# A change to a kernel

A Trainium2 kernel in Tile. Each change is traced through the code before it is run; then its result is given, and at the end why.

## The inputs

From the reference program:

~~~python
D_MODEL = 1024
BATCH = 1
SEQ = 256
DEPTH = 1
N_META = 16
BLOCK_Q = 128
EPS = 1e-6
MLA_HEADS = 8
MLA_Q_RANK = 256
MLA_KV_RANK = 256
MLA_NOPE_DIM = 64
MLA_ROPE_DIM = 32
MLA_V_DIM = 64
MLA_QK_DIM = MLA_NOPE_DIM + MLA_ROPE_DIM
ROPE_THETA = 10000.0
DIFF_HEADS = 4
DIFF_HEAD_DIM = 64
DIFF_V_DIM = 2 * DIFF_HEAD_DIM
DIFF_QK_WIDTH = DIFF_HEADS * 2 * DIFF_HEAD_DIM
DIFF_V_WIDTH = DIFF_HEADS * DIFF_V_DIM
NUM_BUCKETS = 32
MAX_DISTANCE = 128
_S1 = MLA_Q_RANK
_S2 = _S1 + MLA_KV_RANK
_S3 = _S2 + MLA_ROPE_DIM
_S4 = _S3 + DIFF_QK_WIDTH
_S5 = _S4 + DIFF_QK_WIDTH
IN_WIDTH = _S5 + DIFF_V_WIDTH
IN_SPLITS = (_S1, _S2, _S3, _S4, _S5)
MIX_WIDTH = MLA_HEADS * MLA_V_DIM + DIFF_V_WIDTH
PEER_HEADS = 8
PEER_N_KEYS = 128
PEER_N_EXPERTS = PEER_N_KEYS * PEER_N_KEYS
PEER_TOPK = 16
PEER_QUERY_DIM = 256
PEER_SUBKEY_DIM = PEER_QUERY_DIM // 2
PEER_CHUNK = 128
MEM_LEN = 256
HEAD_DIM = 64
CONV_CH = D_MODEL // 4
MOBA_WIDTH = D_MODEL // 2
GLA_WIDTH = D_MODEL // 4
def setup_inputs(seed=0):
    out = dict(first_inputs(seed))
    for name, value in second_inputs(seed + 1).items():
        if name != "x":
            out[name + "_2"] = value
    return out
def setup_inputs(seed=0):
    import zlib
    import numpy as np
    out = dict(_drawn_inputs(seed))
    spreads = {}
    factors = {'mla_q_norm': 5.27,
     'mla_kv_norm': 4.521,
     'mla_qk_norm_q': 5.222,
     'mla_qk_norm_k': 5.171,
     'sc_conv_b_2': 6.914,
     'gla_b_gate_2': 8.0,
     'gla_norm_g_2': 4.787,
     'norm_xattn_g_2': 8.0,
     'norm_mem_g_2': 8.0,
     'ffn_conv_b_2': 27.752,
     'norm_ffn_g_2': 8.0}
    for name, (base, spread) in spreads.items():
        noise = np.random.default_rng([zlib.crc32(name.encode()), seed]).standard_normal(out[name].shape)
        drawn = base * np.exp(spread * noise) if base else spread * noise
        out[name] = __import__('jax').numpy.asarray(drawn.astype(out[name].dtype))
    for name, factor in factors.items():
        out[name] = (out[name] * factor).astype(out[name].dtype)
    return out
~~~

## The kernel

This version passes the check below. Parts that the changes do not touch are left out, as marked.

~~~python
import math
from contextlib import ExitStack
import numpy as np
import concourse.bass as bass
import concourse.tile as tile
from concourse import mybir
F32 = mybir.dt.float32
F32R = mybir.dt.float32r
F16 = mybir.dt.float16
U32 = mybir.dt.uint32
AF = mybir.ActivationFunctionType
OP = mybir.AluOpType
AX = mybir.AxisListType
TABLED = (AF.Exp, AF.Sqrt, AF.Gelu, AF.Silu, AF.Ln)
EPS = 1e-6
P = 128
NM = 16
T = 256
S = NM + T
D = 1024
KD = D // P
NEG = -1e30
FF = 2752
NF = 22
WHOLE = P * (NF - 1)
NSLOT = 90
WARM = 24
ORDER = "K C b C dk C dk k k k dk dk k v b k v q k v q dk dk dq q dq q dq dk dk dq q q dq m dq m m dq m V m m V m V m L V D D D D a a a a"
FEEDS = {"C": ("cq", (0, 1)), "dk": ("dk", (0, 1, 2, 3)), "dq": ("dq", (0, 1, 2, 3)), "k": ("ukn", (0,)), "v": ("uv", (0,)),
# ... lines 30 to 33 left out
BIAS = [30, 0, -60, -200]
MAKERS = {"ckv": "dd", "kr": "a", "cq": "aa", "dk": "aaaa", "dq": "daaa", "ukn": "a", "uv": "a", "uq": "da", "dv": "ddaa",
          "woa": "aaaa", "wob": "aaaa", "xk": "aa", "glr": "a", "gk": "a", "gq": "a", "mk": "aaaa", "mq": "aaaa",
          "mv": "aaaa", "gv": "aa", "go": "da", "cc": "aa", "ch": "aa", "cb": "aa", "wob2": "aaaa", "woa2": "aaaa",
          "xq": "aa", "xv": "aa", "xo": "da", "ua": "a", "ug": "a", "um": "a", "dn": "a"}
AREA = {"s1": 16384, "s2": 6656, "s3": 6656}
def _plan():
    g = []
    def add(name, n, first=0):
        g.extend((name, i) for i in range(first, first + n))
    def steps(order):
        seen = {}
        for t in order.split():
            name, at = FEEDS.get(t, (t, ()))
            if seen.get(t, 0) in at:
                add(name, 1, at.index(seen.get(t, 0)))
            seen[t] = seen.get(t, 0) + 1
# ... lines 51 to 66 left out
def _ffn():
    g = []
    for f in range(NF - 1):
        g += [("ua", f), ("ug", f)]
        if f == 1:
            g.append(("um", NF - 1))
        if f == 5:
            g.append(("dn", NF - 1))
        if f > 1:
            g.append(("dn", f - 2))
    return g + [("dn", NF - 3), ("dn", NF - 2)]
FFN = _ffn()
PLAN = _plan()
def _stat(w):
    k, m = w.shape
    b = w.reshape(k // P, P, m // P, P).transpose(2, 0, 1, 3).reshape(-1, 8, P, P)
    return b.transpose(0, 2, 1, 3)
def _mov(w):
    k, n = w.shape
    j = 1024 // n
    return w.reshape(k // (P * j), j, P, n).transpose(0, 2, 1, 3)
_SWAP = np.concatenate([np.arange(16, 32), np.arange(0, 16)])
def _pad_cols(w, n):
    return np.concatenate([w, np.zeros((w.shape[0], n - w.shape[1]), w.dtype)], 1)
def _units(i):
# ... lines 92 to 105 left out
    dn = i["ffn_w_down_2"][0]
    dn = np.concatenate([dn, np.zeros((NF * P - FF, D), dn.dtype)], 0)
    c = np.ascontiguousarray
    return {
# ... lines 110 to 114 left out
        "wq": _stat(i["peer_w_query"][0]),
        "u": i["peer_u"][0].reshape(P, P, KD, P).transpose(0, 3, 2, 1),
        "v": i["peer_v"][0].reshape(P, P, KD, P),
        "mk": _stat(w2[:, 1280:1792]), "mq": _stat(w2[:, 768:1280]), "mv": _mov(w2[:, 1792:2304]),
        "gq": _stat(w2[:, 2304:2432]), "gk": _stat(w2[:, 2432:2560]), "gv": _mov(w2[:, 2560:2816]),
# ... lines 120 to 122 left out
        "ua": _stat(up[:, :WHOLE]), "ug": _stat(up[:, FF:FF + WHOLE]),
        "um": [None] * (NF - 1) + [_stat(np.concatenate([up[:, WHOLE:FF], up[:, FF + WHOLE:]], 1))[0]],
        "dn": dn.reshape(NF, P, KD, P),
    }
def _cols(v):
    return np.ascontiguousarray(np.reshape(v, (-1, P)).T)
def _vec_list(i):
    def pad(v):
        return np.concatenate([v, np.zeros(P - v.size, v.dtype)])[:, None]
    def halves(v):
        v = np.asarray(v).reshape(-1, 2, FF)
        z = np.zeros((v.shape[0], 2, NF * P - FF), v.dtype)
        z[:, 0] = v[:, 1, WHOLE:]
        return np.concatenate([_cols(np.concatenate([v, z], 2)[a]) for a in range(v.shape[0])], 1)
# ... lines 137 to 160 left out
VEC = {}
_o = 0
for _n, _w in (("attn", 8), ("ffn", 8), ("qn", 2), ("kvn", 2), ("gqn", 1), ("gkn", 1), ("gqr", 1), ("gkr", 1),
               ("dqn", 1), ("dkn", 1), ("subln", 1), ("lamq", 2), ("lamk", 2), ("relb", 4), ("mem", 8), ("mix", 8),
               ("xat", 8), ("ffn2", 8), ("fin", 8), ("scw", 6), ("scb", 2), ("gb", 1), ("gng", 1), ("wg", P),
               ("fcw", 6 * NF), ("fcb", 2 * NF)):
    VEC[_n] = (_o, _w)
    _o += _w
NVEC = _o
def _bucket(d):
    n = np.maximum(d, 0)
    nf = np.maximum(n, 1).astype(np.float32)
    large = 16 + (np.log(nf / np.float32(16)) / np.float32(math.log(8.0)) * np.float32(16)).astype(np.int32)
    return np.where(n < 16, n, np.minimum(large, 31))
NR = 400
def _consts():
# ... lines 177 to 186 left out
    c["iota"] = np.tile(p.astype(f), (P, 1))
# ... lines 188 to 201 left out
    e["far"] = np.tile(np.where(d >= 0, 0.0, NEG).astype(f), (P, 1))
# ... lines 203 to 205 left out
CST, EAR = {}, {}
# ... lines 207 to 211 left out
NEAR = sum(n for _, n in EAR.values())
def _feat(x):
    return np.ascontiguousarray(x.T.reshape(KD, P, -1).transpose(1, 0, 2))
def pack(i):
    u = _units(i)
# ... lines 217 to 221 left out
    return {
# ... lines 223 to 228 left out
        "ear": np.concatenate(list(e.values()) + [np.tile(np.reshape(i["final_norm_g_2"], (1, D)), (P, 1))], 1),
# ... lines 230 to 232 left out
    def __init__(self, t, view, box, shape, chain, dt):
        self.t, self.view, self.box, self.shape, self.chain, self.dt = t, view, box, tuple(shape), chain, dt
    def _of(self, view):
        off = view.__array_interface__["data"][0] - self.t.base
        p0, f0 = divmod(off, self.t.free)
        f1 = f0 + 1 + sum((n - 1) * s for n, s in zip(view.shape[1:], view.strides[1:]))
        return (p0, p0 + view.shape[0], f0, f1)
    def __getitem__(self, idx):
        if self.view is not None:
            v = self.view[idx]
            return _Ref(self.t, v, self._of(v), v.shape, self.chain + (("i", idx),), self.dt)
        s = np.broadcast_to(np.zeros(1, np.int8), self.shape)[idx].shape
        return _Ref(self.t, None, self.box, s, self.chain + (("i", idx),), self.dt)
    def bitcast(self, dt):
        return _Ref(self.t, self.view, self.box, self.shape, self.chain + (("b", dt),), dt)
    def to_broadcast(self, shape):
        return _Ref(self.t, None, self.box, shape, self.chain + (("t", tuple(shape)),), self.dt)
    def rearrange(self, pattern, shape, **kw):
        return _Ref(self.t, None, self.box, shape, self.chain + (("r", pattern, kw),), self.dt)
    def via(self, fn, shape):
        return _Ref(self.t, None, self.box, shape, self.chain + (("f", fn),), self.dt)
# ... lines 254 to 269 left out
    def __init__(self, shape, dt, tag, name):
        keep = np.empty(shape, np.int8)
        self.keep, self.tag, self.name = keep, tag, name
        self.base = keep.__array_interface__["data"][0]
        self.free = int(np.prod(shape[1:]))
        self.tile, self.uses, self.log, self.seq, self.last = None, 0, [], None, None
        self.held = {}
        _Ref.__init__(self, self, keep, (0, shape[0], 0, self.free), shape, (), dt)
# ... lines 278 to 280 left out
TICK, FILL = 10240.0 / 3, 3060.0
AHEAD, PART = 80, 1.0
SINGLE = ("max", "max_index", "match_replace", "reduce_sum", "reduce_max", "tensor_reduce", "reciprocal", "memset")
EARLY = {}
LAG = {"pe": 0.0, "v": 125.0, "s": 143.0, "g": 130.0, "q": 0.0}
CROSS = {"pe": 200.0, "v": 145.0, "s": 150.0, "g": 200.0, "q": 200.0}
class _Engine:
    def __init__(self, flow, name):
        self._flow, self._name = flow, name
    def __getattr__(self, meth):
        return lambda *a, **k: self._flow.op(self._name, meth, a, k)
class Flow:
    def __init__(self, tc, nc):
        self.tc, self.nc = tc, nc
        self.ops, self.tags, self.order = [], {}, {}
        self.bias, self.window, self.psum, self.hold = 0, 60, (), ()
        for n in ("pe", "v", "s", "g", "q"):
            setattr(self, n, _Engine(self, n))
        self.real = {"pe": nc.tensor, "v": nc.vector, "s": nc.scalar, "g": nc.gpsimd, "q": nc.sync}
    def tag(self, tag, pool, bufs):
        self.tags[tag] = (pool, bufs)
        self.order[tag] = []
    def tile(self, shape, dt, tag, name=None):
        t = _Tile(shape, dt, tag, name or tag)
        return t
    def op(self, eng, meth, args, kw):
        o = _Op()
        o.eng, o.meth, o.args, o.kw = eng, meth, args, kw
        o.n = len(self.ops)
        o.prio = o.n + self.bias
        outs = [kw["out"] if "out" in kw else args[0]]
        if kw.get("accum_out") is not None:
# ... lines 313 to 338 left out
    def _track(self, o, a, write, deps):
        p0, p1, f0, f1 = a.box
        keep = []
        for e in a.t.log:
            (b0, b1, g0, g1), w, m = e
            if (write or w) and b0 < p1 and p0 < b1 and g0 < f1 and f0 < g1:
                if m != o.n:
                    deps.add(m)
# ... lines 347 to 351 left out
    def _cost(self, o):
        def free(a):
            return int(np.prod(a.shape[1:]))
# ... lines 355 to 367 left out
        if o.eng == "pe":
# ... lines 369 to 371 left out
            else:
                rhs = args[2]
                m = free(rhs)
                if rhs.dt == F32:
                    o.cost = max(220.0, 4 * m / 2.4 + 5.0)
                    if m < P or rhs.shape[0] < 32:
                        o.cost = 360.0 if rhs.shape[0] < 32 else 250.0
                else:
# ... lines 380 to 382 left out
        elif o.eng == "v":
# ... lines 384 to 393 left out
            tensors = sum(isinstance(a, _Ref) and free(a) > 1 for a in refs) - 1
            o.both = not ps and (tensors > 1 or f < 1) and o.meth not in SINGLE
            if o.meth in ("max", "max_index", "match_replace", "tensor_reduce", "reduce_max", "reduce_sum"):
                src = kw.get("in_", kw.get("in_values", args[1] if len(args) > 1 else None))
# ... lines 398 to 407 left out
    def schedule(self):
# ... lines 409 to 432 left out
        def outrun(o, c):
            for u, (prio, at) in soon[o.eng].items():
                if prio + AHEAD < c[0] and now < at < now + PART * o.cost and fits(ops[u]):
                    return True
            return False
# ... lines 438 to 440 left out
        def fits(o):
            need = {}
            for t in o.tiles:
                for e, end in t.held.items():
                    if e != o.eng and end > now:
                        return False
                if id(t) not in alive:
                    k = need.get(t.tag, 0)
                    if t.seq != nxt[t.tag] + k or busy[t.tag] + k >= self.tags[t.tag][1]:
                        return False
                    need[t.tag] = k + 1
            return True
# ... lines 453 to 455 left out
        while done < len(ops):
            progress = False
            for e in self.real:
                if clock[e] > now or not ready[e]:
                    continue
                aside, pick, best = [], None, None
                tries = 0
                while ready[e] and tries < 400:
                    c = heapq.heappop(ready[e])
                    tries += 1
                    o = ops[c[1]]
                    if not fits(o) or o.cost > 250.0 and e != "q" and outrun(o, c) or o.both and shared["g"] > now:
                        aside.append(c)
                        continue
# ... lines 470 to 563 left out
    def emit(self):
        def real(a):
            return a.real() if isinstance(a, _Ref) else a
        order = self.schedule()
        left = {}
        with self.tc.manual_schedule():
            for o in order:
                for t in o.tiles:
                    if t.tile is None:
                        pool, bufs = self.tags[t.tag]
                        t.tile = pool.tile(list(t.keep.shape), t.dt, name=t.name, tag=t.tag, bufs=bufs)
                f = getattr(self.real[o.eng], o.meth)
                f(*[real(a) for a in o.args], **{k: real(a) for k, a in o.kw.items()})
def build(tc, A, O):
    with ExitStack() as ctx:
        _build(tc, tc.nc, ctx, A, O)
def _build(tc, nc, ctx, A, O):
    fl = Flow(tc, nc)
    PE, V, SC, G, Q = fl.pe, fl.v, fl.s, fl.g, fl.q
    def pool(name, **kw):
        return ctx.enter_context(tc.tile_pool(name=name, bufs=1, **kw))
# ... lines 585 to 590 left out
    fl.psum = ("d", "g", "s", "p")
    fl.tag("dram", dr, 1)
    def one(shape, dt, name):
        fl.tag(name, sb, 1)
        return fl.tile(shape, dt, name)
    vec = one([P, NVEC], F32, "vec")
    cst = one([P, A["cst"].shape[1]], F32, "cst")
    eps = one([P, 2], F32, "eps")
    h1 = one([P, KD, T], F32, "h1")
    ahl = one([P, 2, KD, T], F32R, "ahl")
    ah, al = ahl[:, 0], ahl[:, 1]
    for tag in ("s1", "s2", "s3"):
        fl.tag(tag, sb, 1)
    def area(tag, dt=F32):
        t = fl.tile([P, AREA[tag]], dt, tag)
        at = [0]
        def reg(*dims, back=None):
            n = int(np.prod(dims))
            off = at[0] if back is None else back
            assert off + n <= AREA[tag], (tag, off, dims)
            if back is None:
                at[0] += n
            a = t[:, off:off + n]
            return Grid(a, dims) if len(dims) == 2 else a
        reg.at, reg.tile = at, t
        return reg
    class Grid:
        def __init__(self, flat, dims):
            self.flat, self.dims = flat, dims
# ... lines 620 to 632 left out
    def v_(name, j=0, n=1, rows=slice(None)):
        o = VEC[name][0] + j
        return vec[rows, o:o + n]
    def c_(name, rows=slice(None)):
        o, n = CST[name]
        return cst[rows, o:o + n]
    ident = c_("ident")
    def sm(n=8):
        return fl.tile([P, 32], F32, "sm")[:, :n]
    def bank(tag, name=None):
        return fl.tile([P, 512], F32, tag, name)
    state = {"i": 0}
    def unit(name, hi=None, lo=None):
# ... lines 646 to 648 left out
        by = {"a": "sv", "b": "sg", "c": "vg", "d": "vv"}[by[PLAN[i][1] % len(by)]]
        hi, lo = hi or by[0], lo or by[1]
        state["i"] = i + 1
        early = EARLY.get(name, 0)
        fl.bias -= early
        raw = fl.tile([P, 8, P], F32, "raw")
        Q.dma_start(raw, A["st"][i])
        wh = fl.tile([P, 8, P], F32R, "wh")
        wl = fl.tile([P, 8, P], F32R, "wl")
# ... lines 658 to 661 left out
        (V if lo == "v" else G).tensor_sub(wl, raw, wh.bitcast(F32))
        fl.bias += early
        return wh, wl
    def mm3(out, lh, ll, rh, rl, start, stop, **kw):
        PE.matmul(out, lh, rh, start=start, stop=False, **kw)
        PE.matmul(out, lh, rl, start=False, stop=False, **kw)
        PE.matmul(out, ll, rh, start=False, stop=stop, **kw)
    def stat8(o, w, xh, xl, cols, late=False):
        wh, wl = w
        if late:
            for k in range(8):
                PE.matmul(o, wh[:, k], xh[:, k, cols], start=k == 0, stop=False)
            for k in range(8):
                PE.matmul(o, wh[:, k], xl[:, k, cols], start=False, stop=False)
            for k in range(8):
                PE.matmul(o, wl[:, k], xh[:, k, cols], start=False, stop=k == 7)
            return
        for k in range(8):
            mm3(o, wh[:, k], wl[:, k], xh[:, k, cols], xl[:, k, cols], k == 0, k == 7)
    def wide8(o, w, xhl):
        wh, wl = w
        for k in range(8):
            PE.matmul(o.rearrange("p (a b) -> p a b", (P, 2, T), a=2), wh[:, k], xhl[:, :, k], start=k == 0, stop=False,
                      skip_group_check=True)
            PE.matmul(o[:, T:], wl[:, k], xhl[:, 0, k], start=False, stop=k == 7, skip_group_check=True)
    def dense(name, xh, xl, cols, n, tag="d", w=None, late=False):
        o = bank(tag, name)[:, :n]
        stat8(o, w or unit(name), xh, xl, cols, late)
        return o
    def split(src, hi, lo):
        o = SC.activation(hi, src, AF.Copy)
        V.tensor_sub(lo, src, hi.bitcast(F32))
        return o
    def inv_sqrt(out, acc, scale, e):
        o = SC.activation(out, acc, AF.Sqrt, scale=scale, bias=e)
        V.reciprocal(out, out)
        return o
    def mov(w, n):
        return [a.rearrange("p (k a) c -> p k (a c)", (P, 1024 // n, n), k=1024 // n) for a in w]
    TT = [slice(0, P), slice(P, 2 * P)]
    ALL, XS = slice(0, S), slice(NM, S)
    VC = [slice(0, P), slice(NM, NM + P), slice(NM + P, S)]
    E1, E96 = eps[:, 0:1], eps[:, 1:2]
    KT = [(0, NM), (NM, NM + P), (NM + P, S)]
    QT = [(0, P), (P, 2 * P)]
    def square(src, n, scale=1.0):
        q = fl.tile([P, S], F32, "t")[:, :n]
        SC.activation(q, src, AF.Square, scale=scale)
        return q
    def spread(r, c0, cs, toks, wide=False, tag="g"):
        o = bank(tag)
        for c, (lo, hi) in enumerate(toks):
            n, j = hi - lo, c0 + cs * c
            a = r[:n, j:j + P] if wide else r[:n, j:j + 1].to_broadcast([n, P])
            PE.transpose(o[:, lo:hi], a, c_("ident", slice(0, n))[:, :n])
        return o
    def total(o, sqs, vc):
        for c, sl in enumerate(vc):
            for j, q in enumerate(sqs):
                PE.matmul(o[:, c:c + 1], q[:, sl], c_("one"), start=j == 0, stop=j == len(sqs) - 1)
    def squares(x, n, parts, step, early=None):
        acc = None
        for k in range(0, parts, step):
            q = fl.tile([P, 2 * S], F32, "u")[:, :step * n]
            SC.activation(q.rearrange("p (a b) -> p a b", (P, step, n), a=step), x[:, k:k + step], AF.Square)
            if k + step >= parts and early is not None:
                SC.activation(early, q[:, 0:1], AF.Sqrt)
            if acc is not None:
                V.tensor_add(acc, acc, q)
            else:
                acc = q
        return [acc[:, j * n:(j + 1) * n] for j in range(step)]
    def tok_norm(x, rows=True):
        o = bank("g")
        r = sm(8)
        sq = squares(x, T, KD, 2, r[:, 2:3])
        if rows:
            V.tensor_add(sq[0], sq[0], sq[1])
            sq = sq[:1]
        total(o, sq, TT)
        inv_sqrt(r[:, 0:2], o[:, 0:2], 1.0 / D, E1)
        return r, spread(r, 0, 1, QT)[:, :T] if rows else None
    def gained(x, gain, hi, lo):
        SC.activation(hi, x, AF.Copy, scale=gain)
        V.scalar_tensor_tensor(lo, x, gain, hi.bitcast(F32), op0=OP.mult, op1=OP.subtract)
    r1, r2, r3 = area("s1"), area("s2"), area("s3", F32R)
    x = r1(KD, S)
    V.memset(eps[:, 0:1], EPS)
    V.memset(eps[:, 1:2], 96 * EPS)
    SC.activation(eps[:, 0:1], eps[:, 0:1], AF.Copy)
    SC.dma_start(vec[:, 0:8], A["vec"][:, 0:8])
    for k in range(0, KD, 2):
        (SC if k % 4 else Q).dma_start(x[:, k:k + 2], A["xt"][:, k:k + 2])
        if k == 0:
# ... lines 756 to 759 left out
    def e_(name, rows=slice(None)):
        o, n = EAR[name]
        return ear[rows, o:o + n]
    zero = fl.tile([P, T], F32R, "ch")
    G.memset(zero.bitcast(F32), 0.0)
    warm = bank("p")[:, :T]
    for j in range(WARM):
        PE.matmul(warm, zero[:, :P], zero, start=True, stop=True)
    nh, nl = r3(KD, S), r3(KD, S)
    ckh, ckl, cqh, cql = r3(2, S), r3(2, S), r3(2, T), r3(2, T)
    mq = r1(8, T, back=0)
# ... lines 771 to 778 left out
    rb, wide = r2(NR), r2(1536)
    for k in range(KD):
        gained(x[:, k], v_("attn", k), nh[:, k], nl[:, k])
    pre.append(unit("ckv"))
# ... lines 783 to 792 left out
    o = bank("g")
    total(o, squares(x, S, KD, 2), VC)
    r = sm(12)
    rx, em = r[:, 0:3], r[:, 3:6]
# ... lines 797 to 801 left out
    def inv_rms(acc, m, n, scale, em):
        t = sm(32)[:, :m * n]
        a3, t3 = (a.rearrange("p (c h) -> p c h", (P, m, n), c=m) for a in (acc[:, :m * n], t))
        e3 = em.rearrange("p (c h) -> p c h", (P, m, 1), h=1).to_broadcast([P, m, n])
        V.scalar_tensor_tensor(t3, a3, scale, e3, op0=OP.mult, op1=OP.add)
        SC.activation(t, t, AF.Sqrt)
        V.reciprocal(t, t)
        return t
    def by_head(a, n, m):
        return a.rearrange("p (c f) -> p c f", (P, n, m), c=n)
# ... lines 812 to 820 left out
    def latent(x, n, gain, vc, toks, em, hi, lo):
        acc = bank("g")
        total(acc, squares(x, n, 2, 1), vc)
        r = inv_rms(acc, len(vc), 1, 1.0 / 256, em)
        rep = spread(r, 0, 1, toks)
        for j in range(2):
            V.scalar_tensor_tensor(x[:, j], x[:, j], v_(gain, j), rep[:, :n], op0=OP.mult, op1=OP.mult)
            split(x[:, j], hi[:, j], lo[:, j])
# ... lines 829 to 845 left out
    def latents():
        for j in range(2):
            V.tensor_copy(cq[:, j], dense("cq", nh, nl, XS, T))
            yield
        latent(cq, T, "qn", TT, QT, em[:, 1:3], cqh, cql)
        yield
    def distances():
# ... lines 853 to 855 left out
        drb = fl.tile([4, NR], F32, "dram")
# ... lines 857 to 865 left out
    def pair_norm(name, dst, gain, cols, n, vc, toks, em, tag):
        m = 8 * len(vc)
        acc, w = fl.tile([P, 32], F32, "acc"), wide[:, :64 * m]
# ... lines 869 to 906 left out
    def values():
        wh, wl = mov(unit("uv"), 512)
        first = [fl.tile([P, T], F32R, tag) for tag in ("ch", "cl")]
# ... lines 910 to 930 left out
    def by_head_sums(o, acc, n, m, heads):
        q = fl.tile([P, 2 * S], F32, "u")[:, :512]
        SC.activation(q, o, AF.Square)
        V.reduce_sum(out=acc, in_=heads(q), axis=AX.X)
    def paired(q):
        return q.via(lambda a: bass.AP(tensor=a.tensor, offset=a.offset, ap=[a.ap[0], [256, 2], [160, 2], [1, 96]]), (P, 2, 2, 96))
    def queries():
        acc = fl.tile([P, 32], F32, "acc")
# ... lines 939 to 960 left out
    def diff_queries():
        acc, qt = fl.tile([P, 32], F32, "acc"), Grid(tmp[:, 2944:2944 + 1024], (2, 512))
# ... lines 963 to 986 left out
    def lambdas():
        V.tensor_mul(lam[:, 0:2], v_("lamq", 0, 2), v_("lamk", 0, 2))
        pl = bank("p")
        PE.matmul(pl[:, :2], c_("one").to_broadcast([P, P]), lam[:, 0:2], start=True, stop=True)
        SC.activation(lam[:, 2:4], pl[:, :2], AF.Exp)
        V.tensor_sub(lam[:, 4:5], lam[:, 3:4], lam[:, 2:3])
        V.tensor_scalar(nlam, lam[:, 4:5], -0.2, None, op0=OP.add)
        yield
    NB = [NM + P, S]
    def soft(e, s, bias, scale, m, acc):
        V.tensor_tensor_reduce(out=e, in0=s, in1=bias, op0=OP.add, op1=OP.min, scale=scale, scalar=3e38, accum_out=m)
        SC.activation(e, e, AF.Exp, scale=-1.0, bias=m, accum_out=acc)
    def weigh(b, at, n, a0, a1, v, cols, w):
        pts, pms = w[:, 416:800], w[:, 800:1056]
# ... lines 1001 to 1013 left out
    def mla_head(hd):
        i = hd % 4
        if i == 0:
            mla_head.b, mla_head.st = bank("g"), fl.tile([P, 16], F32, "hs")
# ... lines 1018 to 1052 left out
    def mla_out(j):
        b = bank("g")
        for c in range(2):
            PE.transpose(b[:, TT[c]], om[:, c, P * j:P * j + P], ident)
        split(b[:, :T], ah[:, j], al[:, j])
    ds = sm(32)
    def diff_head(hd):
        w = tmp[:, 1472 * (hd % 3):1472 * (hd % 3) + 1472]
        st = fl.tile([P, 16], F32, "hs")
# ... lines 1062 to 1118 left out
    def mla_heads():
        for hd in range(8):
            mla_head(hd)
            if hd % 4 == 3:
                for j in range(hd // 2 - 1, hd // 2 + 1):
                    mla_out(j)
            yield
    def diff_heads():
        for hd in range(4):
            diff_head(hd)
            yield
    def half_units(name, xh, xl, k0):
        for u in range(4):
            wh, wl = unit(name)
            for i in range(2):
                o = bank("d")[:, :T]
                for k in range(4):
                    mm3(o, wh[:, 4 * i + k], wl[:, 4 * i + k], xh[:, k0 + k], xl[:, k0 + k], k == 0, k == 3)
                V.tensor_add(h1[:, 2 * u + i], h1[:, 2 * u + i], o)
            yield
    def half_dense(*args):
        for _ in half_units(*args):
            pass
# ... lines 1142 to 1146 left out
    for name in ORDER.split():
        if name == "m" and name not in done:
            fl.hold = (fl.ops[-1],)
            Q.dma_start(vec[:, nv:], A["vec"][:, nv:])
            Q.dma_start(cst[:, nc_:], A["cst"][:, nc_:])
            for k in range(0, KD, 4):
                Q.dma_start(h1[:, k:k + 4], A["xt"][:, k:k + 4, XS])
            fl.hold = ()
        done.add(name)
        next(parts[name])
    fl.bias -= 120
    diff_out()
    fl.bias += 120
    half_dense("wob", ah, al, 4)
    def finish(src):
        for k in range(0, KD, 2):
            Q.dma_start(O["o"][:, k:k + 2], src[:, k:k + 2])
        fl.emit()
# ... lines 1165 to 1168 left out
    Q.dma_start(skt[:, :], A["sk"])
    for k in range(KD):
        gained(h1[:, k], v_("ffn", k), ah[:, k], al[:, k])
    rc, rep = tok_norm(h1)
    xn = p2(KD, T, back=0)
    for k in range(KD):
        V.scalar_tensor_tensor(xn[:, k], h1[:, k], v_("ffn", k), rep, op0=OP.mult, op1=OP.mult)
    small = p2(3840, back=2048)
# ... lines 1177 to 1183 left out
    def slots(j, n=1):
        j %= NSLOT
        t, j = (p1, j) if j < 64 else (p3, j - 64)
        return t.tile[:, j * T:(j + n) * T]
    ROUTE = p2.tile[:, 6144:6656].bitcast(F16).rearrange("p (a b) -> p a b", (P, 4, T), a=4)
# ... lines 1189 to 1191 left out
    for g in range(16):
        o = dense("wq", ah, al, slice(0, T), T, late=g == 0)
        qt = fl.tile([P, S], F32, "t")[:, :T]
        SC.activation(qt, o, AF.Copy)
        qts.append(qt)
        if g % 4 == 3:
# ... lines 1198 to 1201 left out
            for c in range(2):
                SC.activation(s_[c].flat[:, (g - 3) * P:(g + 1) * P], ps_s[c], AF.Copy, scale=rc[:, c:c + 1])
    for k in range(KD):
        split(xn[:, k], ah[:, k], al[:, k])
    def top16(src, val, idx):
        V.max(out=val[:, 0:8], in_=src)
        V.max_index(out=idx[:, 0:8], in_max=val[:, 0:8], in_values=src)
        V.match_replace(out=src, in_to_replace=val[:, 0:8], in_values=src, imm_value=-3.3e38)
        V.max(out=val[:, 8:16], in_=src)
        V.max_index(out=idx[:, 8:16], in_max=val[:, 8:16], in_values=src)
    def four(a, n, b, m, k):
        return a.rearrange("p (a b c) -> p a b c", (P, n, b, m), a=n, b=b)
# ... lines 1214 to 1273 left out
    gd = fl.tile([P, 2 * NB16 + 1, 1024], F32, "gd")
    def gates():
        for b in range(NB16):
# ... lines 1277 to 1281 left out
            def row(j):
                r = ROUTE[:, j, 16 * b:16 * b + 16].rearrange("p (b o t) -> p b o t", (P, 8, 1, 2), b=8, o=1)
                return r.to_broadcast([P, 8, P, 2])
# ... lines 1285 to 1291 left out
            flat = [fl.tile([P, 1024], F32, "u") for _ in range(2)]
# ... lines 1293 to 1305 left out
    def gate_load(g, part):
        at = 2048 * (g % 3)
        b = slice(NB16 // 2 * part, NB16 // 2 * part + NB16 // 2)
        t = p2.tile[:, at:at + 2048] if g < LATE else r3.tile[:, at:at + 2048].bitcast(F32)
        side, e = divmod(g, 8)
        Q.dma_start(t.rearrange("p (b e) -> p b e", (P, NB16, P), b=NB16)[:, b],
                    gd[:, side:2 * NB16:2, P * e:P * e + P][:, b])
        loaded[g] = t.rearrange("p (b e t) -> p e b t", (P, 8, NB16, 16), b=NB16, e=8)
    loaded, begun = {}, []
    LATE = (NSLOT + 6) // 8 + 2
    def memory():
        o = bank("g")
        for i in range(4):
            m = fl.tile([P, 2 * S], F32, "u")[:, :2 * T].rearrange("p (k c) -> p k c", (P, 2, T), k=2)
# ... lines 1320 to 1330 left out
        rep = fl.tile([P, S], F32, "t")[:, :T]
# ... lines 1332 to 1334 left out
    def u_unit(j, lo="v"):
        if j % 2 == 0:
            hu[0] = bank("d")
        o = hu[0][:, (j % 2) * T:(j % 2 + 1) * T]
        stat8(o, unit("u", lo=lo), ah, al, slice(0, T))
        if j % 2 == 1:
            SC.activation(slots(j - 1, 2), hu[0], AF.Gelu)
    acc = []
    def v_unit(j, lo="v"):
        if j == 0:
            acc.extend(bank(tag, "acc") for tag in "sspp")
        fl.hold = (begun[-1],) if begun else ()
# ... lines 1347 to 1351 left out
        fl.hold = ()
# ... lines 1353 to 1358 left out
        ch, cl = fl.tile([P, T], F32R, "ch"), fl.tile([P, T], F32R, "cl")
# ... lines 1360 to 1369 left out
        def __init__(self, gen, gates=False):
            self.gen, self.left, self.live, self.gates = gen, 0.0, True, gates
        def step(self, us):
            self.left += us
            while self.live and self.left > 0:
                c = next(self.gen, None)
                if c is None:
                    self.live = False
                else:
                    self.left -= c
        def drain(self):
            self.step(1e9)
# ... lines 1382 to 1396 left out
    for j in range(P - NSLOT, P):
        if j == NSLOT + 6:
            r3 = area("s3", F32R)
            xh, xl, xoh, xol = r3(KD, T), r3(KD, T), r3(2, T), r3(2, T)
        if j == P - 16:
            r2 = area("s2", F32R)
            mh, ml = r2(KD, T), r2(KD, T)
            fl.bias += 200
            rem = memory()
            fl.bias -= 200
        v_unit(j)
    rxm, rxs = rem
# ... lines 1409 to 1423 left out
    FULL = slice(0, T)
# ... lines 1425 to 1440 left out
    for j in range(2):
        V.tensor_mul(xk[:, j], dense("xk", mh, ml, FULL, T), rxs)
    fl.bias += BIAS[0]
    rc, rep = tok_norm(h1)
    fl.bias -= BIAS[0]
    SC.activation(rsb, rep, AF.Copy)
    V.memset(ones64, 1.0)
    pair = [None]
    def gla_gate():
# ... lines 1450 to 1455 left out
        SC.activation(w1_, w1_, AF.Exp, scale=-1.0)
        SC.activation(w1_, w1_, AF.Ln, bias=1.0)
        V.scalar_tensor_tensor(la, la, 0.0, w1_, op0=OP.min, op1=OP.subtract)
        for n in range(4):
            sl = slice(64 * n, 64 * n + 64)
            V.tensor_tensor_scan(out=cs_[:, sl], data0=ones64, data1=la[:, sl], initial=0.0, op0=OP.mult, op1=OP.add)
    def gla_keys():
        V.tensor_mul(gk, dense("gk", ah, al, FULL, T, "s"), rsb)
        yield
        V.scalar_tensor_tensor(gq, dense("gq", ah, al, FULL, T, "p"), 32 ** -0.5, rsb, op0=OP.mult, op1=OP.mult)
        last = cs_.rearrange("p (n c) -> p n c", (P, 4, 64), n=4)[:, :, 63]
        V.tensor_scalar(gsm[:, 0:4], last, 1.0 / 16, None, op0=OP.mult)
        SC.activation(gsm[:, 4:8], gsm[:, 0:4], AF.Exp)
        SC.activation(qd, cs_, AF.Exp, scale=1.0 / 16)
        V.tensor_mul(qd, qd, gq)
        SC.activation(kd, cs_, AF.Exp, scale=-1.0 / 16)
        V.tensor_mul(kd, kd, gk)
        for n in range(4):
            sl = slice(64 * n, 64 * n + 64)
            SC.activation(ke[:, sl], cs_[:, sl], AF.Exp, scale=-1.0 / 16, bias=gsm[:, n:n + 1])
        V.tensor_mul(ke, ke, gk)
        yield
    def by_token(name, n, units, dst, f):
        o = [bank("d")[:, :n] for _ in range(2)]
        j = 1024 // n
        for u in range(units):
            wh, wl = mov(unit(name), n)
            for c in range(2):
                for k in range(j):
                    kk = j * u + k
                    mm3(o[c], ah[:, kk, TT[c]], al[:, kk, TT[c]], wh[:, k], wl[:, k], kk == 0, kk == 7)
            if u == units - 1:
                for c in range(2):
                    SC.activation(dst[:, c], o[c], f, scale=rc[:, c:c + 1])
            yield
    def gla_scores():
        p = bank("g")
        for c in range(2):
            PE.transpose(p[:, TT[c]], ke[:, TT[c]], ident)
        V.tensor_copy(kt[:, :], p[:, :T])
        V.tensor_tensor(four(qz, 2, 4, P, 0), qd.rearrange("p (n o c) -> p n o c", (P, 2, 1, P), n=2, o=1).to_broadcast([P, 2, 4, P]),
                        c_("hm").rearrange("p (n h o) -> p n h o", (P, 1, 4, 1), n=1, o=1).to_broadcast([P, 2, 4, P]), op=OP.mult)
        V.memset(at_, 0.0)
        for c in range(2):
            p = bank("g")
            PE.matmul(p, kd[:, TT[c]], qz[:, 512 * c:512 * c + 512], start=True, stop=True)
            V.copy_predicated(at_[:, 512 * c:512 * c + 512].rearrange("p (h s) -> p h s", (P, 4, P), h=4),
                              c_("tri").bitcast(U32).rearrange("p (o s) -> p o s", (P, 1, P), o=1).to_broadcast([P, 4, P]),
                              p.rearrange("p (h s) -> p h s", (P, 4, P), h=4))
        pu = [bank("g") for _ in range(2)]
        for n in range(3):
            c, half = divmod(n, 2)
            rows = slice(64 * half, 64 * half + 64)
            u = pu[half][:, T * c:T * c + T]
            PE.matmul(u, kt[rows, c], gv[rows, c], start=True, stop=True)
            s3 = sst[:, n].rearrange("p (h e) -> p h e", (P, 4, 64), h=4)
            V.tensor_tensor(s3, u.rearrange("p (h e) -> p h e", (P, 4, 64), h=4),
                            c_("hm").rearrange("p (h o) -> p h o", (P, 4, 1), o=1).to_broadcast([P, 4, 64]), op=OP.mult)
            if n:
                V.scalar_tensor_tensor(sst[:, n], sst[:, n - 1], gsm[:, 4 + n:5 + n], sst[:, n], op0=OP.mult, op1=OP.add)
    def gla_out():
        p = bank("g")
        for c in range(2):
            for h in range(4):
                PE.matmul(p[:, T * c + 64 * h:T * c + 64 * h + 64], at_[:, 512 * c + P * h:512 * c + P * h + P],
                          gv[:, c, 64 * h:64 * h + 64], start=c == 0 and h == 0, stop=False, skip_group_check=True)
            for n in range(max(1, 2 * c), 2 * c + 2):
                rows = slice(64 * (n % 2), 64 * (n % 2) + 64)
                PE.matmul(p[rows, T * c:T * c + T], qd[:, 64 * n:64 * n + 64], sst[:, n - 1],
                          start=False, stop=n == 3, skip_group_check=True)
        sq = fl.tile([P, 2 * S], F32, "u")[:, :512]
        SC.activation(sq, p, AF.Square)
        z = sm(16)
        V.reduce_sum(out=z[:, 0:8], in_=by_head(sq, 8, 64), axis=AX.X)
        inv_sqrt(z[:, 8:16], z[:, 0:8], 1.0 / 64, E1)
        zb = z[:, 8:16].rearrange("p (c f) -> p c f", (P, 8, 1), f=1).to_broadcast([P, 8, 64])
        V.tensor_tensor(by_head(og.flat, 8, 64), by_head(p, 8, 64), zb, op=OP.mult)
        V.tensor_mul(og.flat, og.flat, go.flat)
        b = bank("g")
        for j in range(2):
            for c in range(2):
                PE.transpose(b[:, T * j + P * c:T * j + P * c + P], og[:, c, P * j:P * j + P], ident)
        for j in range(2):
            gained(b[:, T * j:T * j + T], v_("gng"), xh[:, j], xl[:, j])
    def conv():
        for j in range(2):
            V.tensor_mul(cc[:, j], dense("cc", ah, al, FULL, T), rsb)
            yield
        for j in range(2):
            V.tensor_mul(cu[:, j], dense("ch", ah, al, FULL, T), rsb)
            V.tensor_mul(cu[:, j], cu[:, j], cc[:, j])
            V.tensor_scalar(ca[:, j], cu[:, j], v_("scw", 4 + j), v_("scb", j), op0=OP.mult, op1=OP.add)
            V.scalar_tensor_tensor(ca[:, j, 1:], cu[:, j, :T - 1], v_("scw", 2 + j), ca[:, j, 1:], op0=OP.mult, op1=OP.add)
            V.scalar_tensor_tensor(ca[:, j, 2:], cu[:, j, :T - 2], v_("scw", j), ca[:, j, 2:], op0=OP.mult, op1=OP.add)
            yield
        for j in range(2):
            V.tensor_mul(cu[:, j], dense("cb", ah, al, FULL, T), rsb)
            V.tensor_mul(cu[:, j], cu[:, j], ca[:, j])
            split(cu[:, j], xh[:, 2 + j], xl[:, 2 + j])
            yield
    def moba_head(hd):
        j, rows = hd // 2, slice(64 * (hd % 2), 64 * (hd % 2) + 64)
        w = tmp[:, 768 * (hd % 4):768 * (hd % 4) + 768]
        pts = w[:, 384:768]
        s, pt, st = bank("s"), bank("p"), fl.tile([P, 16], F32, "hs")
        for q in range(2):
            n = P * (q + 1)
            sq, e = s[:, P * q:P * q + n], w[:, P * q:P * q + n]
            PE.matmul(sq, mq[rows, j, TT[q]], mk[rows, j, :n], start=True, stop=True)
            soft(e, sq, c_("dist")[:, T - n:], -2.0 ** -(hd + 1), st[:, q:q + 1], st[:, 2 + q:3 + q])
            V.reciprocal(st[:, 4 + q:5 + q], st[:, 2 + q:3 + q])
            V.tensor_scalar(e, e, st[:, 4 + q:5 + q], None, op0=OP.mult)
            for m in range(q + 1):
                at = P * (q + m)
                PE.transpose(pt[:, at:at + P], e[:, m * P:(m + 1) * P], ident)
        SC.activation(pts, pt[:, :384], AF.Copy)
        if hd % 2 == 0:
            pair[0] = bank("g")[:, :T]
        v = slice(64 * hd, 64 * hd + 64)
        PE.matmul(pair[0][rows], mv2[:, 0, v], pts[:, :T], start=True, stop=False, skip_group_check=True)
        PE.matmul(pair[0][rows, P:], mv2[:, 1, v], pts[:, T:], start=False, stop=True, skip_group_check=True)
    def moba_keys():
        for j in range(4):
            V.tensor_mul(mk[:, j], dense("mk", ah, al, FULL, T), rsb)
            yield
    def moba_queries():
        for j in range(4):
            V.scalar_tensor_tensor(mq[:, j], dense("mq", ah, al, FULL, T), c_("mqs")[:, j:j + 1], rsb, op0=OP.mult, op1=OP.mult)
            yield
    def moba_heads():
        for hd in range(8):
            moba_head(hd)
            if hd % 2:
                split(pair[0], xh[:, 4 + hd // 2], xl[:, 4 + hd // 2])
            yield
    def once(f):
        f()
        yield
    convs, keys2 = conv(), gla_keys()
    parts = {"lr": once(gla_gate), "gk": keys2, "gq": keys2, "mk": moba_keys(), "mq": moba_queries(),
             "mv": by_token("mv", 512, 4, mv2, AF.Copy), "h": moba_heads(), "gv": by_token("gv", 256, 2, gv, AF.Copy),
             "S": once(gla_scores), "go": by_token("go", 256, 2, go, AF.Silu), "O": once(gla_out),
             "cc": convs, "ch": convs, "cb": convs, "wob2": half_units("wob2", xh, xl, 4), "woa2": half_units("woa2", xh, xl, 0)}
    for name in ORDER2.split():
        next(parts[name])
    xq = mq
    for k in range(KD):
        gained(h1[:, k], v_("xat", k), ah[:, k], al[:, k])
    fl.bias += BIAS[1]
    rc, _ = tok_norm(h1, False)
    fl.bias -= BIAS[1]
    nrc = sm(2)
    V.tensor_scalar(nrc, rc[:, 0:2], -1.0, None, op0=OP.mult)
    for j in range(2):
        SC.activation(xq[:, j], dense("xq", ah, al, FULL, T, late=j == 0), AF.Copy, scale=-0.125)
    def xattn_head(hd):
        j, rows = hd // 2, slice(64 * (hd % 2), 64 * (hd % 2) + 64)
        s, pt, st = bank("s"), bank("p"), fl.tile([P, 16], F32, "hs")
        w = tmp[:, 1024 * hd:1024 * hd + 1024]
        for c in range(2):
            sc = s[:, T * c:T * c + T]
            PE.matmul(sc, xq[rows, j, TT[c]], xk[rows, j], start=True, stop=True)
            V.tensor_reduce(out=st[:, 6 + c:7 + c], in_=sc, axis=AX.X, op=OP.min)
            V.tensor_mul(st[:, c:c + 1], st[:, 6 + c:7 + c], rc[:, c:c + 1])
            e = w[:, T * c:T * c + T]
            SC.activation(e, sc, AF.Exp, scale=nrc[:, c:c + 1], bias=st[:, c:c + 1], accum_out=st[:, 2 + c:3 + c])
            V.reciprocal(st[:, 4 + c:5 + c], st[:, 2 + c:3 + c])
            V.tensor_scalar(e, e, st[:, 4 + c:5 + c], None, op0=OP.mult)
            for m in range(2):
                PE.transpose(pt[:, m * T + c * P:m * T + c * P + P], e[:, m * P:(m + 1) * P], ident)
        pts = w[:, 512:1024]
        SC.activation(pts, pt, AF.Copy)
        if hd % 2 == 0:
            pair[0] = bank("g")[:, :T]
        for m in range(2):
            PE.matmul(pair[0][rows], xv[:, m, 64 * hd:64 * hd + 64], pts[:, m * T:m * T + T], start=m == 0, stop=m == 1)
    o = [bank("d")[:, :T] for _ in range(2)]
    for u in range(2):
        wh, wl = mov(unit("xv"), T)
        for c in range(2):
            for k in range(4):
                kk = 4 * u + k
                mm3(o[c], mh[:, kk, TT[c]], ml[:, kk, TT[c]], wh[:, k], wl[:, k], kk == 0, kk == 7)
    for c in range(2):
        V.tensor_scalar(xv[:, c], o[c], rxm[:, c:c + 1], None, op0=OP.mult)
    fl.bias += BIAS[3]
    for hd in range(4):
        xattn_head(hd)
        if hd % 2:
            split(pair[0], xoh[:, hd // 2], xol[:, hd // 2])
    fl.bias -= BIAS[3]
    for u in range(2):
        wh, wl = unit("xo")
        for i in range(4):
            o = bank("d")[:, :T]
            for k in range(2):
                mm3(o, wh[:, 2 * i + k], wl[:, 2 * i + k], xoh[:, k], xol[:, k], k == 0, k == 1)
            V.tensor_add(h1[:, 4 * u + i], h1[:, 4 * u + i], o)
    for k in range(KD):
        gained(h1[:, k], v_("ffn2", k), ah[:, k], al[:, k])
    fl.bias += BIAS[2]
    rc, rep = tok_norm(h1)
    SC.activation(rsb, rep, AF.Copy)
    fl.bias -= BIAS[2]
    facc = [bank(tag, "facc") for tag in "sspp"]
    NORMED = 4
    r3b = area("s3", F32R)
    flat = r3b(2 * KD * T)
    nhl = flat.rearrange("p (a k t) -> p a k t", (P, 2, KD, T), a=2, k=KD)
    mh_, ml_ = r3b(T), r3b(T)
    fl.bias += 250
    for k in range(KD):
        t = fl.tile([P, 2 * S], F32, "u")[:, :T]
        V.scalar_tensor_tensor(t, h1[:, k], v_("ffn2", k), rsb, op0=OP.mult, op1=OP.mult)
        split(t, flat[:, T * k:T * k + T], flat[:, T * (KD + k):T * (KD + k) + T])
    fl.bias -= 250
    FOUR = [(c, half) for c in range(2) for half in range(2)]
    r2 = area("s2")
    hT, fin, junk = [r2(512) for _ in range(4)], r2(D), r2(512)
    def up(name, dst, j, tag):
        o = fl.tile([P, S], F32, "t")[:, :T]
        if j % NF < NORMED:
            V.tensor_mul(o, dense(name, ah, al, FULL, T, tag, late=j in (0, NF)), rsb)
        else:
            b = bank(tag, name)
            wide8(b, unit(name), nhl)
            SC.activation(o, b[:, T:], AF.Copy)
            V.tensor_tensor(o, b[:, :T], o, op=OP.add)
        SC.activation(dst, o, AF.Copy, scale=v_("fcw", 4 * NF + j))
        V.scalar_tensor_tensor(dst[:, 1:], o[:, :T - 1], v_("fcw", 2 * NF + j), dst[:, 1:], op0=OP.mult, op1=OP.add)
        V.scalar_tensor_tensor(dst[:, 2:], o[:, :T - 2], v_("fcw", j), dst[:, 2:], op0=OP.mult, op1=OP.add)
    def gate(f, sg, fa, fg, rows, ch, cl):
        SC.activation(sg, fa, AF.Silu, bias=v_("fcb", f, 1, rows))
        V.scalar_tensor_tensor(sg, fg, v_("fcb", NF + f, 1, rows), sg, op0=OP.add, op1=OP.mult)
        return split(sg, ch, cl)
    held, down = {}, {}
    def down_part(f, parts):
        ch, cl, n = held[f]
        wh, wl = down[f]
        for c, half in parts:
            rh, rl = (a[:n, 4 * half:4 * half + 4].rearrange("p k c -> p (k c)", (n, 512)) for a in (wh, wl))
            o = facc[2 * c + half]
            for k, (a, b) in enumerate(((ch, rh), (ch, rl), (cl, rh))):
                PE.matmul(o, a[:n, TT[c]], b, start=f == 0 and k == 0, stop=f == NF - 2 and k == 2)
    for name, f in FFN:
        w = tmp[:, 768 * (f % 4):768 * (f % 4) + 768]
        fa, fg, sg = w[:, :T], w[:, T:2 * T], w[:, 2 * T:3 * T]
        if name == "ua":
            up("ua", fa, f, "d")
        elif name == "ug":
            up("ug", fg, NF + f, "g" if f else "d")
            ch, cl = fl.tile([P, T], F32R, "ch"), fl.tile([P, T], F32R, "cl")
            held[f] = ch, cl, P
            last = gate(f, sg, fa, fg, slice(0, P), ch, cl)
        elif name == "um":
            n = FF - WHOLE
            up("um", cu[:, 0], f, "d")
            Q.dma_start(cu[:n, 1], cu[n:2 * n, 0])
            held[f] = mh_, ml_, n
            gate(f, ca[:n, 0], cu[:n, 0], cu[:n, 1], slice(0, n), mh_[:n], ml_[:n])
        else:
            down[f] = unit("dn")
            if f < NF - 3 or f == NF - 1:
                down_part(f, FOUR)
            if f in (6, 8, 10, 12):
                c, half = divmod(f // 2 - 3, 2)
                o = bank("d")
                for k in range(4):
                    PE.transpose(o[:, P * k:P * k + P], h1[:, 4 * half + k, TT[c]], ident)
                SC.activation(hT[2 * c + half], o, AF.Copy)
            if f == 4:
                Q.dma_start(fin, A["ear"][:, NEAR:])
    for part in FOUR:
        for f in (NF - 3, NF - 2):
            down_part(f, (part,))
    r = sm(16)
    fl.hold = (last,)
    SC.activation(r[:, 12:13], c_("one"), AF.Sqrt)
    fl.hold = ()
    for c in range(2):
        for i in (2 * c, 2 * c + 1):
            V.tensor_tensor(hT[i], facc[i], hT[i], op=OP.add)
            SC.activation(junk, hT[i], AF.Square, accum_out=r[:, i:i + 1])
        for i in range(2 * c, 2 * c + 2 - c):
            (V if c else G).tensor_mul(hT[i], hT[i], fin[:, 512 * (i % 2):512 * (i % 2) + 512])
        V.tensor_add(r[:, 4 + c:5 + c], r[:, 2 * c:2 * c + 1], r[:, 2 * c + 1:2 * c + 2])
        inv_sqrt(r[:, 6 + c:7 + c], r[:, 4 + c:5 + c], 1.0 / D, E1)
    SC.activation(hT[2], hT[2], AF.Copy, scale=r[:, 7:8])
    V.scalar_tensor_tensor(hT[3], hT[3], r[:, 7:8], fin[:, 512:], op0=OP.mult, op1=OP.mult)
    for i in range(2):
        V.tensor_scalar(hT[i], hT[i], r[:, 6:7], None, op0=OP.mult)
    for i in range(4):
        (SC if i == 2 else Q).dma_start(O["o"][:, i // 2, 512 * (i % 2):512 * (i % 2) + 512], hT[i])
    fl.emit()
_SHAPES = (("st", (len(PLAN), P, 8, P)), ("xt", (P, KD, S)), ("mt", (P, KD, T)), ("sk", (P, 16, P)), ("vec", (P, NVEC)),
           ("cst", (P, sum(n for _, n in CST.values()))), ("ear", (P, NEAR + D)))
def kernel(**inputs):
    import concourse.bacc as bacc
    from concourse.bass_utils import run_bass_kernel_spmd
    arrays = {n: np.ascontiguousarray(a) for n, a in pack({k: np.asarray(v) for k, v in inputs.items()}).items()}
    nc = bacc.Bacc("TRN2", target_bir_lowering=False, num_devices=1)
    ins = {n: nc.dram_tensor(n, s, F32, kind="ExternalInput").ap() for n, s in _SHAPES}
    outs = {"o": nc.dram_tensor("o", (P, 2, D), F32, kind="ExternalOutput").ap()}
    with tile.TileContext(nc) as tc:
        build(tc, ins, outs)
    r = run_bass_kernel_spmd(nc, [arrays], core_ids=[0])
    o = r.results[0]["o"]
    return np.ascontiguousarray(o.transpose(1, 0, 2).reshape(1, T, D))
~~~

## The check

Each version is built for the chip and then run in the instruction-level simulator with its race detector on. The run must end, and the outputs must be finite and agree with the reference within bounds. A version can fail by a data race, a semaphore race, a deadlock, NaN or inf, wrong values, a read of memory that it has not written, or a refusal by the build. The simulator fills memory that was never written with NaN and refuses most reads of bytes that still belong to an earlier tile. Tile gives a tile its slot at its first write; tiles of one tag take their slots in the order in which the code first writes them, while other ready work may be reordered; a deadlock over slots is found when the kernel is built. The race detector takes semaphore waits and drains, with what follows from them, as order. Queue order serves between TensorE's matmuls and transposes, except in the row-tile case below; on another engine it does not order a compute instruction's write after an earlier compute instruction's read, whatever the distance. It also counts as data races, when nothing orders them, two engines on one PSUM bank and 32-partition quadrant, reads included; two matmuls from different row tiles of one tiling mode into one bank and quadrant; and two Pool instructions in which different Q7 cores both read or both write the same 16 partitions, the cores being counted from each operand's start partition. A wait on an engine's compute instruction covers its earlier compute instructions. Most reads of SBUF or PSUM bytes last written under another tensor's name are refused, padding included.

## Change 1, to the kernel above

~~~diff
--- before.py
+++ after.py
@@ -1658,23 +1658,21 @@
     SC.activation(rsb, rep, AF.Copy)
     fl.bias -= BIAS[2]
     facc = [bank(tag, "facc") for tag in "sspp"]
-    NORMED = 4
+    NORMED = 12
     r3b = area("s3", F32R)
     flat = r3b(2 * KD * T)
     nhl = flat.rearrange("p (a k t) -> p a k t", (P, 2, KD, T), a=2, k=KD)
     mh_, ml_ = r3b(T), r3b(T)
-    fl.bias += 250
-    for k in range(KD):
+    def normed(k):
         t = fl.tile([P, 2 * S], F32, "u")[:, :T]
         V.scalar_tensor_tensor(t, h1[:, k], v_("ffn2", k), rsb, op0=OP.mult, op1=OP.mult)
         split(t, flat[:, T * k:T * k + T], flat[:, T * (KD + k):T * (KD + k) + T])
-    fl.bias -= 250
     FOUR = [(c, half) for c in range(2) for half in range(2)]
     r2 = area("s2")
     hT, fin, junk = [r2(512) for _ in range(4)], r2(D), r2(512)
     def up(name, dst, j, tag):
         o = fl.tile([P, S], F32, "t")[:, :T]
-        if j % NF < NORMED:
+        if j % NF < NORMED or name == "um":
             V.tensor_mul(o, dense(name, ah, al, FULL, T, tag, late=j in (0, NF)), rsb)
         else:
             b = bank(tag, name)
@@ -1707,6 +1705,8 @@
             ch, cl = fl.tile([P, T], F32R, "ch"), fl.tile([P, T], F32R, "cl")
             held[f] = ch, cl, P
             last = gate(f, sg, fa, fg, slice(0, P), ch, cl)
+            if 2 < f < 3 + KD:
+                normed(f - 3)
         elif name == "um":
             n = FF - WHOLE
             up("um", cu[:, 0], f, "d")
~~~

### Trace

1. The hunks.
   - `NORMED = 12` moves f = 4..11 of `ua` and `ug` from `wide8` to `dense`. Banks `d` and `g`, `ah`, `al` and `rsb` are touched.
   - The eager loop over `k` becomes `normed(k)`, and both `fl.bias` lines around it go. It touches tag `u`, `h1`, `rsb` and `flat` in `s3`.
   - `up` sends `um` to `dense`.
   - After `gate` in the `ug` branch, `normed(f - 3)` runs under `2 < f < 3 + KD`.

2. Is every column of `nhl` written before `wide8` reads it? With KD = 8 the guard admits f = 3..10, so k = 0..7. Trip f=3 writes `flat[:, 0:256]` and `flat[:, 2048:2304]`. Trip f=6, with k=3, writes 768:1024 and 2816:3072. Trip f=10, with k=7, writes 1792:2048 and 3840:4096. The union is all 4096 columns. The first `ua` or `ug` with `j % NF >= 12` is `ua` 12, created after `ug` 10 and `ug` 11. `wide8` reads `xhl[:, :, k]`, exactly these columns. The ranges and the creation order agree.

3. `um` is the exception: `_ffn` places it at f == 1, before any `normed` call, and its j is 21, so `21 % 22 < 12` is false. Would it read unwritten `nhl`? The added `or name == "um"` selects `dense(name, ah, al, ...)`, which reads `ah` and `al`, filled by the `ffn2` gain loop. The hazard closes there. `late=j in (0, NF)` is false for 21, so `stat8` runs its `mm3` loop over k = 0..7.

4. Does `um` keep its value and layout? `_stat(...)[0]` gives the same eight k blocks either way. All 128 output rows are formed, and n = 2752 - 2688 = 64, so rows 64..127 still reach `cu[:n, 1]` through the DMA. `dense` times `rsb` equals the normalized product, since `rsb` depends only on the token. The three split products are the same in both forms. The `fcw` indices still use j = 21.

5. Middle and edge trips: `ug` 11 has j = 33, 33 % 22 = 11, and goes dense on bank `g`. `ug` 12 has j = 34, remainder 12, and goes wide. `ug` 20 has j = 42, remainder 20, also wide. Each path takes one bank and one `unit`, so `FFN` and `PLAN` still agree. A dense bank is read by one `V.tensor_mul` of columns 0:256, exactly those written with `start=k == 0`.

6. `rsb` now lives until f = 11. Could FFN work overwrite it? In the starting code `rsb` is still read at f = 2 and 3, after `um` at f = 1 has written `cu` and `ca`; those do not cover it. The `tmp` slices repeat modulo four, and slices 0..2 are written before the f = 3 reads. Slice 3's `fa` is written before `ug` 3 reads `rsb`. Slice 3's remaining columns are not settled this way; the `rsb` declaration is left out.

7. Could `rsb` sit in the old `s2` or `s3` tile and outlive its slot? For `s3`, the starting loop wrote the new `flat` at k=0 while k=1..7 still read `rsb`, and from k=2 those reads need a slot of tag `u`, which has two, that only the blocked `split`s of k=0 and k=1 would free; one slot would already have stuck, so `s3` is excluded. For `s2`, the new tile is first written by `fin` at dn 4 and by `hT` at dn 6. An old `s2` holding `rsb` would block these until f = 11, with transposes holding `d` banks. No printed line places `rsb` there, and none excludes it. This stays a residual doubt.

8. First write of the new `s3` tile: it is now `mh_` from the `um` gate at f = 1 instead of `flat`. The old tile's last printed readers are the `xo` matmuls on `xoh` and `xol`, which do not depend on the new tile. No cycle forms. `mh_` and `ml_` are written on 64 rows and read as `a[:n]`, also 64.

9. Neighbours of the moved work: after `tok_norm`, the printed FFN code uses tag `u` only in `normed`. Each tile is written by `scalar_tensor_tensor` on 256 columns, and `split` reads those same 256. Its inputs are SBUF operands starting at partition 0. The removed bias lines carry only priority, no waits. Data order comes from `_track`, which is partly left out, and Tile's semaphores. `h1` has no later writer, so the transposes for `hT` only share reads.

10. Accumulation: `facc` is still opened by f=0 and closed by f=20, with dn 21 issued at f = 5 after its gate at f = 1. `h1`, `ah` and `al` are not rewritten.

11. The riskiest new access is the early `um`, closed by `or name == "um"`; next is `nhl` at f = 12, closed by the guard ending at f = 10. The unseen home of `rsb` is the only open doubt. The forecast is that the version passes.

Verdict before the run: it passes the check (chance of passing: 88 in 100).

### Result

The version passed the check. It also gave the right result on a Trainium2 chip.

## Why change 1 passed

A near version read memory that it had not written, or went out of bounds:

~~~text
RuntimeError: Attempt to read data for sbuf tensor s3_12429 (id: 1474) accessed memory that's potentially conflicting with
  - s3_9687 (line 574, 
~~~

From that version to this one:

~~~diff
--- before.py
+++ after.py
@@ -1673,5 +1673,5 @@
     def up(name, dst, j, tag):
         o = fl.tile([P, S], F32, "t")[:, :T]
-        if j % NF < NORMED:
+        if j % NF < NORMED or name == "um":
             V.tensor_mul(o, dense(name, ah, al, FULL, T, tag, late=j in (0, NF)), rsb)
         else:
~~~

The weakest place is `um`. `_ffn` puts it at f == 1, after `ua` 1 and `ug` 1, while the change delays the first write of `nhl` to `normed(0)` at f = 3 and the last to `normed(7)` at f = 10. Its index is j = NF - 1 = 21, so `j % NF < NORMED` is false with `NORMED = 12`, and the test alone would send it to `wide8(b, unit(name), nhl)`.

The added `or name == "um"` sends it to `dense(name, ah, al, ...)` times `rsb`. That path reads only operands already filled.

The near version differs in that condition alone. Its refusal names `s3_12429`, conflicting with `s3_9687`: the differing line adds or removes only `um`'s read of `nhl`, so this is the tile that holds `nhl`, read where its bytes still belonged to the earlier `s3` tile. The deciding rule, given with the check and shown by the message, is that bytes must be written under a tile's own name before most reads of them, such as this matmul's. `_track` can order a read only after writers already created, so it could not help there.

The other wide reads are safe: `ua` 12 is the first, after all eight `normed` calls have filled columns 0 to 4095. In the passing kernel before the change, the eager loop filled `nhl` before the FFN loop, which protected `um`.

The trace in hindsight. Step 3 decided it: it found `um` at f == 1 with j = 21 and closed the early read with `or name == "um"`. Step 2 closed the reads from f = 12. The recount agrees: k = 0..7, 4096 columns, remainders 11, 12 and 20 for j = 33, 34 and 42. Steps 6 and 7 left the home of `rsb` open because its declaration is left out; the build and run settle that its longer life causes no deadlock over slots and no overwrite the check sees, and the chip run also gave the right result. Step 9 rested partly on `_track`, which is partly left out.

To carry over. When an eager fill of a shared tile is spread over a later loop, list every reader in the real issue order, including units placed out of index order such as `um`, and check that each one follows the last fill or takes another path.
